# Rescheduling of the even layer's index scoring, top-k rounds and attention pairs, with double-buffered attention probabilities

A Trainium2 kernel in raw Bass, reviewed for correctness before it was run.

## The reference

~~~python
import math
import jax, jax.numpy as jnp
from jax import lax
import numpy as np
D_MODEL = 1024
BATCH = 1
SEQ = 512
DEPTH = 2
N_EVEN = (DEPTH + 1) // 2
N_ODD = DEPTH // 2
D_FF = 256 * ((8 * D_MODEL // 3 + 255) // 256)
NORM_EPS = 1e-6
SC_WIDTH = D_MODEL // 2
SC_KERNEL = 3
ATT_HEAD_DIM = 64
ATT_HEADS = D_MODEL // 128
ATT_WIDTH = ATT_HEADS * ATT_HEAD_DIM
IDX_HEADS = D_MODEL // 128
IDX_DIM = ATT_HEAD_DIM
TOPK_MAX = 256
Q_BLOCK = 128
EV_MIX_WIDTH = SC_WIDTH + ATT_WIDTH
EV_PROJ = 3 * SC_WIDTH + 3 * ATT_WIDTH + IDX_HEADS * IDX_DIM + IDX_DIM + IDX_HEADS
DN_HEAD_DIM = 128
DN_HEADS = D_MODEL // 128
DN_WIDTH = DN_HEADS * DN_HEAD_DIM
DN_KERNEL = 4
CHUNK = 64
OD_PROJ = 4 * DN_WIDTH + 2 * DN_HEADS
ROPE_THETA = 500000.0
ROPE_DIM = ATT_HEAD_DIM // 4
kernel_name = "hybrid_conv_dsa_gdn_macaron"
def rmsnorm(x, gain):
    xf = x.astype(jnp.float32)
    y = xf * lax.rsqrt(jnp.mean(xf * xf, axis=-1, keepdims=True) + NORM_EPS)
    return (y * gain.astype(jnp.float32)).astype(x.dtype)
def l2norm(x):
    xf = x.astype(jnp.float32)
    return (xf * lax.rsqrt(jnp.sum(xf * xf, axis=-1, keepdims=True) + NORM_EPS)).astype(x.dtype)
def split_cols(t, sizes):
    return jnp.split(t, np.cumsum(sizes)[:-1].tolist(), axis=-1)
def swiglu(h, w_gate, w_up, w_down):
    return (jax.nn.silu(h @ w_gate) * (h @ w_up)) @ w_down
def rope_tables(positions):
    inv_freq = ROPE_THETA ** (-jnp.arange(0, ROPE_DIM, 2, dtype=jnp.float32) / ROPE_DIM)
    ang = positions.astype(jnp.float32)[..., None] * inv_freq
    return jnp.cos(ang), jnp.sin(ang)
def apply_partial_rope(x, cos, sin):
    half = ROPE_DIM // 2
    c = cos[:, :, None, :].astype(x.dtype)
    s = sin[:, :, None, :].astype(x.dtype)
    x1, x2, rest = x[..., :half], x[..., half:ROPE_DIM], x[..., ROPE_DIM:]
    return jnp.concatenate([x1 * c - x2 * s, x2 * c + x1 * s, rest], axis=-1)
def causal_depthwise_conv(u, w):
    width, seq = w.shape[0], u.shape[1]
    up = jnp.pad(u, ((0, 0), (width - 1, 0), (0, 0)))
    out = up[:, 0:seq] * w[0]
    for j in range(1, width):
        out = out + up[:, j:j + seq] * w[j]
    return out
def dsa_attention(q, k, v, q_idx, k_idx, w_idx, top_k):
    bsz, seq, heads, hd = q.shape
    n_blocks = seq // Q_BLOCK
    key_pos = jnp.arange(seq, dtype=jnp.int32)
    scale = hd ** -0.5
    gather = jax.vmap(lambda t, i: t[i])
    def blocks(t):
        return jnp.moveaxis(t.reshape((bsz, n_blocks, Q_BLOCK) + t.shape[2:]), 1, 0)
    def one_block(args):
        start, qb, qib, wb = args
        tpos = start + jnp.arange(Q_BLOCK, dtype=jnp.int32)
        admissible = key_pos[None, :] <= tpos[:, None]
        score = jax.nn.relu(jnp.einsum('bthd,bsd->bths', qib, k_idx))
        score = jnp.einsum('bths,bth->bts', score, wb).astype(jnp.float32)
        score = jnp.where(admissible[None], score, -jnp.inf)
        _, sel = lax.top_k(score, top_k)
        k_sel = gather(k, sel)
        v_sel = gather(v, sel)
        logits = jnp.einsum('bthd,btkhd->bthk', qb, k_sel).astype(jnp.float32) * scale
        valid = (sel <= tpos[None, :, None])[:, :, None, :]
        probs = jax.nn.softmax(jnp.where(valid, logits, -jnp.inf), axis=-1).astype(v.dtype)
        return jnp.einsum('bthk,btkhd->bthd', probs, v_sel)
    starts = jnp.arange(n_blocks, dtype=jnp.int32) * Q_BLOCK
    out = lax.map(one_block, (starts, blocks(q), blocks(q_idx), blocks(w_idx)))
    return jnp.moveaxis(out, 0, 1).reshape(bsz, seq, heads * hd)
def conv_sparse_attn_mixer(h, cos, sin, w_in, conv_w, w_out, top_k):
    bsz, seq, _ = h.shape
    parts = split_cols(h @ w_in, [SC_WIDTH] * 3 + [ATT_WIDTH] * 3 + [IDX_HEADS * IDX_DIM, IDX_DIM, IDX_HEADS])
    sc_b, sc_c, sc_x, q, k, v, q_idx, k_idx, w_idx = parts
    y_conv = sc_b * causal_depthwise_conv(sc_c * sc_x, conv_w)
    q = apply_partial_rope(q.reshape(bsz, seq, ATT_HEADS, ATT_HEAD_DIM), cos, sin)
    k = apply_partial_rope(k.reshape(bsz, seq, ATT_HEADS, ATT_HEAD_DIM), cos, sin)
    v = v.reshape(bsz, seq, ATT_HEADS, ATT_HEAD_DIM)
    q_idx = apply_partial_rope(q_idx.reshape(bsz, seq, IDX_HEADS, IDX_DIM), cos, sin)
    k_idx = apply_partial_rope(k_idx[:, :, None, :], cos, sin)[:, :, 0]
    w_idx = w_idx * (IDX_HEADS * IDX_DIM) ** -0.5
    y_attn = dsa_attention(q, k, v, q_idx, k_idx, w_idx, top_k)
    return jnp.concatenate([y_conv, y_attn], axis=-1) @ w_out
def gated_delta_rule(q, k, v, g, beta):
    bsz, seq, heads, dk = q.shape
    dv = v.shape[-1]
    n_chunks = seq // CHUNK
    def chunks(t):
        t = jnp.moveaxis(t, 2, 1).astype(jnp.float32)
        return t.reshape(t.shape[:2] + (n_chunks, CHUNK) + t.shape[3:])
    q, k, v, g, beta = (chunks(t) for t in (q, k, v, g, beta))
    g = jnp.cumsum(g, axis=-1)
    causal = jnp.tril(jnp.ones((CHUNK, CHUNK), dtype=bool))
    strict = jnp.tril(jnp.ones((CHUNK, CHUNK), dtype=bool), k=-1)
    diff = g[..., :, None] - g[..., None, :]
    decay = jnp.where(causal, jnp.exp(jnp.where(causal, diff, 0.0)), 0.0)
    k_beta = k * beta[..., None]
    a_mat = jnp.where(strict, jnp.einsum('bhnid,bhnjd->bhnij', k_beta, k) * decay, 0.0)
    eye = jnp.eye(CHUNK, dtype=jnp.float32)
    t_inv = lax.linalg.triangular_solve(a_mat + eye, jnp.broadcast_to(eye, a_mat.shape),
                                        left_side=True, lower=True, unit_diagonal=True)
    u = jnp.einsum('bhnij,bhnjd->bhnid', t_inv, v * beta[..., None])
    w = jnp.einsum('bhnij,bhnjd->bhnid', t_inv, k_beta * jnp.exp(g)[..., None])
    intra = jnp.einsum('bhnid,bhnjd->bhnij', q, k) * decay
    q_dec = q * jnp.exp(g)[..., None]
    k_dec = k * jnp.exp(g[..., -1:] - g)[..., None]
    chunk_decay = jnp.exp(g[..., -1])
    xs = tuple(jnp.moveaxis(t, 2, 0) for t in (u, w, intra, q_dec, k_dec, chunk_decay))
    def step(state, inp):
        u_n, w_n, intra_n, q_n, k_n, d_n = inp
        v_new = u_n - jnp.einsum('bhcd,bhde->bhce', w_n, state)
        out = jnp.einsum('bhcd,bhde->bhce', q_n, state) + jnp.einsum('bhij,bhje->bhie', intra_n, v_new)
        state = state * d_n[..., None, None] + jnp.einsum('bhcd,bhce->bhde', k_n, v_new)
        return state, out
    state0 = jnp.zeros((bsz, heads, dk, dv), jnp.float32)
    _, out = lax.scan(step, state0, xs)
    out = jnp.moveaxis(out, 0, 2).reshape(bsz, heads, seq, dv)
    return jnp.moveaxis(out, 1, 2)
def gated_deltanet_mixer(h, w_in, conv_w, a_log, dt_bias, o_gain, w_out):
    bsz, seq, _ = h.shape
    qkv, z, b_raw, a_raw = split_cols(h @ w_in, [3 * DN_WIDTH, DN_WIDTH, DN_HEADS, DN_HEADS])
    qkv = jax.nn.silu(causal_depthwise_conv(qkv, conv_w))
    q, k, v = (t.reshape(bsz, seq, DN_HEADS, DN_HEAD_DIM) for t in jnp.split(qkv, 3, axis=-1))
    q = l2norm(q) * DN_HEAD_DIM ** -0.5
    k = l2norm(k)
    beta = jax.nn.sigmoid(b_raw.astype(jnp.float32))
    g = -jnp.exp(a_log.astype(jnp.float32)) * jax.nn.softplus(a_raw.astype(jnp.float32) + dt_bias.astype(jnp.float32))
    o = gated_delta_rule(q, k, v, g, beta).astype(h.dtype)
    o = rmsnorm(o, o_gain) * jax.nn.silu(z.reshape(bsz, seq, DN_HEADS, DN_HEAD_DIM))
    return o.reshape(bsz, seq, DN_WIDTH) @ w_out
def setup_inputs(seed: int = 0) -> dict:
    key = jax.random.key(seed)
    ks = jax.random.split(key, 16)
    f32 = jnp.float32
    def nrm(k, shape, fan_in):
        return jax.random.normal(k, shape, f32) * fan_in ** -0.5
    x = jax.random.normal(ks[0], (BATCH, SEQ, D_MODEL), f32)
    positions = jnp.broadcast_to(jnp.arange(SEQ, dtype=jnp.int32), (BATCH, SEQ))
    norm_gain = 1.0 + 0.02 * jax.random.normal(ks[1], (DEPTH, 3, D_MODEL), f32)
    ffn_w_gate = nrm(ks[2], (DEPTH, 2, D_MODEL, D_FF), D_MODEL)
    ffn_w_up = nrm(ks[3], (DEPTH, 2, D_MODEL, D_FF), D_MODEL)
    ffn_w_down = nrm(ks[4], (DEPTH, 2, D_FF, D_MODEL), D_FF)
    ev_w_in = nrm(ks[5], (N_EVEN, D_MODEL, EV_PROJ), D_MODEL)
    ev_conv_w = nrm(ks[6], (N_EVEN, SC_KERNEL, SC_WIDTH), SC_KERNEL)
    ev_w_out = nrm(ks[7], (N_EVEN, EV_MIX_WIDTH, D_MODEL), EV_MIX_WIDTH)
    od_w_in = nrm(ks[8], (N_ODD, D_MODEL, OD_PROJ), D_MODEL)
    od_conv_w = nrm(ks[9], (N_ODD, DN_KERNEL, 3 * DN_WIDTH), DN_KERNEL)
    od_a_log = jnp.log(jax.random.uniform(ks[10], (N_ODD, DN_HEADS), f32, 1.0, 16.0))
    dt = jnp.exp(jax.random.uniform(ks[11], (N_ODD, DN_HEADS), f32, math.log(1e-3), math.log(1e-1)))
    od_dt_bias = dt + jnp.log(-jnp.expm1(-dt))
    od_o_gain = 1.0 + 0.02 * jax.random.normal(ks[12], (N_ODD, DN_HEAD_DIM), f32)
    od_w_out = nrm(ks[13], (N_ODD, DN_WIDTH, D_MODEL), DN_WIDTH)
    final_gain = 1.0 + 0.02 * jax.random.normal(ks[14], (D_MODEL,), f32)
    return {"x": x, "positions": positions, "norm_gain": norm_gain,
            "ffn_w_gate": ffn_w_gate, "ffn_w_up": ffn_w_up, "ffn_w_down": ffn_w_down,
            "ev_w_in": ev_w_in, "ev_conv_w": ev_conv_w, "ev_w_out": ev_w_out,
            "od_w_in": od_w_in, "od_conv_w": od_conv_w, "od_a_log": od_a_log,
            "od_dt_bias": od_dt_bias, "od_o_gain": od_o_gain, "od_w_out": od_w_out,
            "final_gain": final_gain}
def reference(x, positions, norm_gain, ffn_w_gate, ffn_w_up, ffn_w_down, ev_w_in, ev_conv_w, ev_w_out,
              od_w_in, od_conv_w, od_a_log, od_dt_bias, od_o_gain, od_w_out, final_gain):
    top_k = min(TOPK_MAX, x.shape[1] // 4)
    cos, sin = rope_tables(positions)
    for layer in range(DEPTH):
        i = layer // 2
        x = x + 0.5 * swiglu(rmsnorm(x, norm_gain[layer, 0]), ffn_w_gate[layer, 0], ffn_w_up[layer, 0], ffn_w_down[layer, 0])
        h = rmsnorm(x, norm_gain[layer, 1])
        if layer % 2 == 0:
            x = x + conv_sparse_attn_mixer(h, cos, sin, ev_w_in[i], ev_conv_w[i], ev_w_out[i], top_k)
        else:
            x = x + gated_deltanet_mixer(h, od_w_in[i], od_conv_w[i], od_a_log[i], od_dt_bias[i], od_o_gain[i], od_w_out[i])
        x = x + 0.5 * swiglu(rmsnorm(x, norm_gain[layer, 2]), ffn_w_gate[layer, 1], ffn_w_up[layer, 1], ffn_w_down[layer, 1])
    return rmsnorm(x, final_gain)
_drawn_inputs = setup_inputs
def setup_inputs(seed=0):
    import zlib
    import numpy as np
    out = dict(_drawn_inputs(seed))
    spreads = {}
    factors = {}
    for name, (base, spread) in spreads.items():
        noise = np.random.default_rng([zlib.crc32(name.encode()), seed]).standard_normal(out[name].shape)
        drawn = base * np.exp(spread * noise) if base else spread * noise
        out[name] = __import__('jax').numpy.asarray(drawn.astype(out[name].dtype))
    for name, factor in factors.items():
        out[name] = (out[name] * factor).astype(out[name].dtype)
    return out
~~~

## The kernel before

This version passed the check below.

Parts that the change does not touch are left out, as marked.

~~~python
from contextlib import ExitStack
import numpy as np
import concourse.bass as bass
from concourse import mybir
F32 = mybir.dt.float32
F32R = mybir.dt.float32r
I32 = mybir.dt.int32
ALU = mybir.AluOpType
ACT = mybir.ActivationFunctionType
P = 128
D = 1024
T = 512
KT = D // P
TT = T // P
DFF = 2816
FT = DFF // P
HALF = FT // 2
NFFN = 4
EPS = 1e-6
HEADS = 8
HD = 64
TOPK = T // 4
ROUNDS = TOPK // 8
LEVELS = 7
NEG = -3.0e38
MARK = -3.3e38
SPLIT = -3.15e38
EV_UNITS = [("ik", 0)] + [("iq", m) for m in range(4)] + [("k", m) for m in range(4)] + [("q", m) for m in range(4)] \
    + [("v", m) for m in range(4)] + [(w, m) for m in range(4) for w in "cxb"]
OD_UNITS = [("ba", 0)] + [(w, h) for h in range(HEADS) for w in "kqv"] + [("z", h) for h in range(HEADS)]
ROPED = ("iq", "k", "q")
FFN_UNITS, FFN_STEPS = 2 * FT + 2 * KT, FT + KT
EV_N, EV_S = FFN_UNITS, FFN_STEPS
EVO_N, EVO_S = EV_N + len(EV_UNITS), EV_S + len(EV_UNITS)
F1_N, F1_S = EVO_N + KT, EVO_S + KT
F2_N, F2_S = F1_N + FFN_UNITS, F1_S + FFN_STEPS
OD_N, OD_S = F2_N + FFN_UNITS, F2_S + FFN_STEPS
ODO_N, ODO_S = OD_N + len(OD_UNITS), OD_S + len(OD_UNITS)
F3_N, F3_S = ODO_N + KT, ODO_S + KT
FFN_AT = [(0, 0), (F1_N, F1_S), (F2_N, F2_S), (F3_N, F3_S)]
N_END = F3_N + FFN_UNITS
# ... lines 42 to 46 left out
ODO0 = OD0 + len(OD_UNITS)
GU3 = ODO0 + KT
GU_ROW = [GU0, GU1, GU2, GU3]
ROWS8 = GU3 + 2 * FT
BLK = 16
BLOCKS = P // BLK
LOW = 4
UPPER = range(LOW + 1, LEVELS + 1)
CONSTS = ["ident", "ones", "tri", "neg_future", "rot", "dup", "dup_rot", "block", "block_eye"] + [f"level{l}" for l in UPPER]
def unit_width(n):
    for n0, _ in FFN_AT:
        if n0 + 2 * FT <= n < n0 + FFN_UNITS:
            return HALF * P
    return KT * P
PAIRS = HEADS // 2
def ev_extras():
    idx = [("idx", b, j) for b in range(1, TT) for j in range(PAIRS)]
    top = [("top", b, r) for b in range(1, TT) for r in range(ROUNDS)]
    out = {}
    for u in range(len(EV_UNITS)):
        for k in (3, 6):
            if u >= 8 and idx:
                out[u * KT + k] = [idx.pop(0)]
        for k in (2, 4, 5, 7) if 14 <= u < 18 else (2, 5, 7):
            if u >= 10 and top:
                out[u * KT + k] = [top.pop(0)]
    assert not idx and not top
    return out
POOL_UNIT = 4
ATT_SLOT = 17 * KT + 6
ATT_STEPS = {"logits": 0, "scale": 3, "turn": 5, "values": 8, "mix": 10}
def attention_slots():
    slots = len(EV_UNITS) * KT - ATT_SLOT - max(ATT_STEPS.values())
    out = {}
    for p in range(ATT_PAIRS):
        for step, at in ATT_STEPS.items():
            out.setdefault(ATT_SLOT + p * slots // ATT_PAIRS + at, []).append((step, p))
    for steps in out.values():
        steps.sort(key=lambda e: e[1])
    return out
STACK_LAG = 5
CHAIN1 = {"spread": -22, "decay": -18, "mask": -17, "tri": -15, "kk": -12, "amat": -11, "blocks": -10, "lvl5": -9,
          "qdec": -6, "lvl6": -5, "rows": -4, "rk": 4, "cv": 5, "gram": 6, "intra": 8, "kdec": 11, "lvl7": 6, "turn": 10, "y5": 12, "t5": 14,
          "y6": 16, "t6": 18, "y7": 20, "t7": 22}
CHAIN2 = {"new0": 2, "st0": 4, "ks1": 6, "new1": 8, "st1": 10, "ks2": 12, "new2": 14, "st2": 16, "ks3": 18, "new3": 20,
          "out": 22, "osquare": 23, "osum": 26, "orstd": 28, "fin": 31}
SOONEST = {"spread": 10, "decay": 11, "mask": 12, "tri": 13}
TURNED = ("turn", "y5", "t5", "y6", "t6", "y7", "t7")
RECURRED = ("new0", "st0", "ks1", "new1", "st1", "ks2", "new2", "st2", "ks3", "new3", "out")
LATER = {0: {**{n: 6 for n in TURNED}, **{n: 4 for n in RECURRED}, "kk": 2, "amat": 2, "blocks": 2, "gram": 1,
             "lvl7": -11, "osquare": 3, "osum": 2, "orstd": 1, "fin": 1}}
TAP_SLOTS = (2, 3, 4)
SILU_SLOT = {"k": 5, "q": 5, "v": 7}
FIRST = 4
BLK_TILE = 3
SP_BLOCKS, ACT_BLOCKS = range(5), range(5, BLOCKS)
def delta_slots():
    per = 3 * KT
    out = {}
    for g in range(HEADS):
        for behind, chain in ((2, CHAIN2), (1, CHAIN1)):
            for name, at in chain.items():
                slot = max(per * (g + behind) + FIRST + at, SOONEST.get(name, 0)) + LATER.get(g, {}).get(name, 0)
                out.setdefault(slot, []).append((g, name))
    for stages in out.values():
        stages.sort(key=lambda e: e[0])
    assert max(out) < 4 * HEADS * KT
    return out
LN_EXP, SILU = "natural_log_exp_and_others", "silu_and_others"
ACCS = KT - 1
HALF0 = KT * P // 2
P_STORES = (2, 5)
V_STORES = tuple(m for m in range(KT) if m not in P_STORES)
STORES = [(0, "v", 1), (1, "v", 2), (2, "p", 1), (3, "v", 3), (4, "v", 4), (6, "v", 5), (5, "p", 2), (7, "v", 6)]
UP = LEVELS - LOW
TU = 2 * UP
TM = 2 * UP - 1
N_SIDE = 17
IDX_PAIRS, ATT_PAIRS = (TT - 1) * PAIRS, TT * PAIRS
STACKED = 16 * 4
# ... lines 127 to 133 left out
def pi_parts(value, count, bits=7):
    parts = []
    for _ in range(count):
        scale = 2.0 ** (np.floor(np.log2(value)) - bits + 1)
        parts.append(float(np.floor(value / scale) * scale))
        value -= parts[-1]
    return parts
def program(nc, A, out):
    with ExitStack() as ctx:
        def sem(name):
            return ctx.enter_context(nc.semaphore(name))
        def sb(name, shape, dt=F32):
            return nc.alloc_sbuf_tensor(name, [P] + shape, dt)
# ... lines 147 to 156 left out
        eps = sb("eps", [2])
        silu_g = sb("silu_g", [2, T])
        act_f = sb("act_f", [2, T])
        sq = sb("sq", [2, T])
        sq_acc = sb("sq_acc", [T])
        rstd = sb("rstd", [T])
        hf = sb("hf", [2, T])
        const = {name: consts[:, i, :] for i, name in enumerate(CONSTS)}
        region = nc.sbuf_base
# ... lines 166 to 169 left out
                self.at = region0
            def __call__(self, name, shape, dt=F32):
                t = nc.alloc_sbuf_tensor_at(name, [P] + shape, dt, offset=self.at)
                self.at += int(np.prod(shape)) * 4
                self.at = (self.at + 31) // 32 * 32
                assert self.at <= region_end, (name, self.at, region_end)
                return t
        ffn = Plan()
        a_hi, a_lo = ffn("a_hi", [FT, T], F32R), ffn("a_lo", [FT, T], F32R)
        ev = Plan()
        emix_hi, emix_lo = ev("emix_hi", [KT, T], F32R), ev("emix_lo", [KT, T], F32R)
        k_dup = ev("k_dup", [HEADS, 2, T], F32R)
        y_f = nc.alloc_sbuf_tensor_at("y_f", [P, 4, T], F32, offset=ev.at)
        cosT, sinT = ev("cosT", [T]), ev("sinT", [T])
        ik_dup = ev("ik_dup", [2, T], F32R)
        vtok = ev("vtok", [TT, 4, P])
        roped_in = hf
        cbuf, ubuf = ev("cbuf", [T]), sq_acc
        score3 = ev("score3", [T])
        score = {1: raw[:, 0, KT * P:KT * P + 2 * P], 2: raw[:, 1, KT * P:KT * P + 3 * P], 3: score3[:]}
        relu_s = sq
        probs = silu_g
        split_hl = (silu_g, act_f)
        probsT = ev("probsT", [2, TT, P])
        relu_of = (sq[:], probsT[:].rearrange("p e t c -> p e (t c)"))
        w_idx = ev("w_idx", [TT, HEADS])
        top8 = ev("top8", [8])
        amax, asum = ev("amax", [2]), ev("asum", [2])
        amax_n, arcp = ev("amax_n", [2]), ev("arcp", [2])
        ev_conv = ev("ev_conv", [4, 3])
        def stack(kind, h):
            return (emix_hi, emix_lo)[h % 2][:, (0 if kind == "iq" else 4) + h // 2, :]
        od = Plan()
        omix_hi, omix_lo = od("omix_hi", [KT, T], F32R), od("omix_lo", [KT, T], F32R)
        o_n = nc.alloc_sbuf_tensor_at("o_n", [P, KT, T], F32, offset=region0 + KT * T * 4)
        qc, kc, vc = od("qc", [3, T]), od("kc", [3, T]), od("vc", [2, T])
        g_b = silu_g[:, 0, :].rearrange("p (t c) -> p t c", t=TT)
        e_row = od("e_row", [TT, P])
        g_row = od("g_row", [P])
        dec_t, dec = od("dec_t", [2, TT, P]), od("dec", [TT, P])
        a_mat = od("a_mat", [TT, P])
        b_low, b_top = od("b_lvl", [2, TT, P]), silu_g[:, 1, :].rearrange("p (t c) -> p t c", t=TT)
        b_lvl = {5: b_low[:, 0], 6: b_low[:, 1], 7: b_top}
        diag = act_f[:, 0, :].rearrange("p (t c) -> p t c", t=TT)
# ... lines 214 to 223 left out
        blk = nc.alloc_sbuf_tensor_at("blk", [P, TT, BLK, BLK], F32, offset=region0 + BLK_TILE * T * 4)
        pre = hf[:, 1, :]
        state, v_new = od("state", [2, P]), od("v_new", [2, P])
        g_tok, g_cum, neg_g = (od(n, [TT, HEADS]) for n in ("g_tok", "g_cum", "neg_g"))
# ... lines 228 to 233 left out
        prod = nc.alloc_psum_tensor("prod", [P, 4, T], F32)
        misc = nc.alloc_psum_tensor("misc", [P, 4, T], F32)
        blocks = nc.dram_tensor("blocks", (HEADS, BLOCKS, TT, BLK, BLK), F32).ap()
        g_rows = nc.dram_tensor("g_rows", (HEADS, TT, P), F32).ap()
# ... lines 238 to 260 left out
        att_hi, att_ready = sem("att_hi"), sem("att_ready")
        turned, probsT_ready, pv_done, y_taken = sem("turned"), sem("probsT_ready"), sem("pv_done"), sem("y_taken")
        tap_done, conv_done, act_done = sem("tap_done"), sem("conv_done"), sem("act_done")
        ba_turned, ba_tok_in, gate_exp = sem("ba_turned"), sem("ba_tok_in"), sem("gate_exp")
# ... lines 265 to 279 left out
        def conv_dst(kind, h):
            return {"q": qc[:, h % 3, :], "k": kc[:, h % 3, :], "v": vc[:, h % 2, :]}.get(kind)
        def conv_channel(kind, h):
            return "qkv".index(kind) * HEADS + h
        block = ctx.enter_context(nc.Block())
        extras = ev_extras()
        att_slots = attention_slots()
        od_slots = delta_slots()
        @block.sync
        def _(sp):
# ... lines 290 to 320 left out
            sp.dma_start(freq[:], A["freq"]).then_inc(ev_in, 16)
            sp.dma_start(hf[:, 1, :].bitcast(I32), A["pos"].broadcast_to([P, T])).then_inc(ev_in, 16)
            ffn_loads(0, 4)
            for u in range(4):
# ... lines 325 to 383 left out
        def _(pe):
# ... lines 385 to 473 left out
            def ev_extra_pe(slot):
                for kind, b, j in extras.get(slot, []):
                    if kind == "idx":
                        idx_pe(b, j)
            def ev_side_pe(u):
# ... lines 479 to 502 left out
                if p == 0:
                    pe.wait_ge(roped, N_SIDE)
                    pe.wait_ge(stacked[0], 6 * STACKED)
                    pe.wait_ge(stacked[1], 6 * STACKED)
                else:
                    pe.wait_ge(masked, p)
                w = (b + 1) * P
                for e in range(2):
                    for part in range(2):
                        ins = pe.matmul(prod[:, 1 + 2 * e, 0:w], stack("q", 2 * j + e)[:, b * P:(b + 1) * P],
                                        k_dup[:, 2 * j + e, part, 0:w], start=part == 0, stop=part == 1)
                ins.then_inc(logit_mm, 1)
            def att_turn(p):
                b = p // PAIRS
                pe.wait_ge(probs_ready, p + 1)
                if p == 0:
                    pe.wait_ge(relu_done, IDX_PAIRS)
                else:
                    pe.wait_ge(probsT_ready, p)
                for e in range(2):
                    for c in range(b + 1):
                        ins = pe.transpose(misc[:, 1 + e, c * P:(c + 1) * P], probs[:, e, c * P:(c + 1) * P],
                                           const["ident"])
                ins.then_inc(turned, 1)
            def att_pv(p):
                b, j = p // PAIRS, p % PAIRS
                pe.wait_ge(probsT_ready, p + 1)
                if p >= 1:
                    pe.wait_ge(y_taken, p)
                for c in range(b + 1):
                    ins = pe.matmul(misc[:, 3, 0:2 * P].rearrange("p (e c) -> p e c", e=2), vtok[:, c, j, :],
                                    probsT[:, :, c, :], start=c == 0, stop=c == b)
                ins.then_inc(pv_done, 1)
            def att_pe(step, q):
                if step == "logits":
                    att_logits(q)
                elif step == "turn":
                    att_turn(q)
                elif step == "values":
                    att_pv(q)
            for u in range(len(EV_UNITS)):
                s = EV_S + u
                bank_free(s)
                if u == 0:
                    first_unit(1, EV_N, prod[:, 2 * (s % 2), :])
                    continue
                def between(k, u=u):
                    if u == 1 and k == 0:
                        square_sum(1)
                    for step, q in att_slots.get(u * KT + k, []):
                        att_pe(step, q)
                    if k == (7 if u == 1 else 3):
                        ev_side_pe(u - 1)
                    ev_extra_pe(u * KT + k)
                unit(EV_N + u, prod[:, 2 * (s % 2), :], 0, h_act, True, True, between=between)
            out_pe(EVO_N, EVO_S, lambda k: (emix_hi[:, k, :], emix_lo[:, k, :]),
                   lambda k: pe.wait_ge(emix_ready, k + 1) if k < 4 else pe.wait_ge(att_ready, k - 3))
            ffn_pe(1)
            ffn_pe(2)
            def prep_pe(j):
                if j == 2:
                    pe.wait_ge(evac, OD_S + 1)
                    pe.wait_ge(rstd_ready, 5)
                    for t in range(TT):
                        ins = pe.matmul(misc[:, 0, t * 16:(t + 1) * 16], hf[:, 0, t * P:(t + 1) * P],
                                        const["ident"][:, 0:16], start=True, stop=True)
                    ins.then_inc(ba_turned, 1)
                if j == 9:
                    pe.wait_ge(g_ready, 1)
                    pe.matmul(misc[:, 1, 0:TT * HEADS], const["tri"], g_tok[:].rearrange("p t h -> p (t h)"),
                              start=True, stop=True).then_inc(gcum_mm, 1)
                    pe.matmul(misc[0:TT * HEADS, 2, 0:P], g_tok[:].rearrange("p t h -> p (t h)"), const["tri"],
                              start=True, stop=True).then_inc(gcum_mm, 1)
# ... lines 576 to 579 left out
            M = [tiles(misc[:, i, :]) for i in range(4)]
            X = [tiles(prod[:, i, :]) for i in (1, 3)]
# ... lines 582 to 587 left out
            def stage_pe(g, name):
# ... lines 589 to 604 left out
                elif name == "gram":
# ... lines 606 to 613 left out
                    ins.then_inc(gram_mm, 1)
                elif name == "turn":
                    pe.wait_ge(t_made, g + 1)
                    pe.wait_ge(gram_used, 2 * g + 1)
# ... lines 618 to 671 left out
            for u in range(len(OD_UNITS)):
# ... lines 673 to 677 left out
                def between(k, u=u):
# ... lines 679 to 681 left out
                    prep_pe(slot)
                    for g, name in od_slots.get(slot, []):
                        stage_pe(g, name)
                unit(OD_N + u, prod[:, 2 * (s % 2), :], 0, h_act, True, True, between=between)
# ... lines 686 to 693 left out
        def _(act):
# ... lines 695 to 699 left out
            def split(n, i=0):
# ... lines 701 to 705 left out
                w = unit_width(n)
                act.activation(w_hi[:, n % 2, 0:w], raw[:, n % 4, 0:w], ACT.Copy).then_inc(hi_ready, 1)
            def tile(r, m, ready, count):
                if m == KT - 1:
# ... lines 710 to 713 left out
            def hi(r, m):
                if r < 6:
                    act.activation(h_hi[:, m, :], x[:, m, :], ACT.Copy, scale=gains[:, r, m:m + 1])\
                        .then_inc(hhi_ready, 1)
            def square(r, m):
# ... lines 719 to 721 left out
            def norm(r):
                act.wait_ge(sum_done, r + 1)
                link(act.activation(rstd[:], misc[:, 0, :], ACT.Ln, bias=eps[:, 0:1], scale=1.0 / D))
                act.activation(rstd[:], rstd[:], ACT.Exp, scale=-0.5).then_inc(rstd_ready, 1)
            def ffn_act(f):
                n0, s0 = FFN_AT[f]
                def pair(i, tail=False, peeled=False):
                    for u in range(4):
# ... lines 730 to 737 left out
                        if u % 2 == 1:
                            act.wait_ge(a_scaled, FT * f + u // 2 + 1 + 2 * sem_i)
                            dst = a_hi[:, jj, :] if jj is not None else \
                                a_hi[:, bass.ds(i * 2 + u // 2, 1), :].rearrange("p a c -> p (a c)")
                            act.activation(dst, act_f[:, s % 2, :], ACT.Copy).then_inc(ahi_ready, 1)
                        else:
                            act.wait_ge(gate_scaled, FT * f + u // 2 + 1 + 2 * sem_i)
                            act.activation(silu_g[:, s % 2, :], silu_g[:, s % 2, :], ACT.Silu).then_inc(silu_done, 1)
                split(n0 + 2)
                norm(norm_of(f))
# ... lines 748 to 760 left out
            for k in range(KT):
                act.wait_ge(x_in[k], 16)
                hi(0, k)
                if k < 2:
                    a = slice(k * HALF0, (k + 1) * HALF0)
                    act.wait_ge((half_in, raw_in[0])[k], 16)
                    act.activation(w_hi[:, 0, a], raw[:, 0, a], ACT.Copy).then_inc((half_hi, hi_ready)[k], 1)
                if k == KT - 1:
                    split(1)
            for k in range(KT):
                square(0, k)
            ffn_act(0)
            split(EV_N + 2)
            norm(1)
            act.wait_ge(ang_ready, 1)
            for i in range(2):
                act.activation((sinT, cosT)[i][:], hf[:, i, :], ACT.Sin).then_inc(trig_ready, 1)
            def ev_extra_act(slot):
                for kind, b, j in extras.get(slot, []):
                    if kind == "idx":
                        p, w = (b - 1) * PAIRS + j, (b + 1) * P
                        act.wait_ge(idx_mm, p + 1)
                        if p >= 2:
                            act.wait_ge(idx_added, 2 * (p - 1))
                        act.activation(relu_of[p % 2][:, :, 0:w], misc[:, 1:3, 0:w], ACT.Relu).then_inc(relu_done, 1)
            def att_act(step, p):
                b, j = p // PAIRS, p % PAIRS
                w = (b + 1) * P
                if step == "logits":
                    act.wait_ge(masked, p + 1)
                    if p >= 1:
                        act.wait_ge(turned, p)
                    for e in range(2):
                        ins = act.activation(probs[:, e, 0:w], relu_s[:, e, 0:w], ACT.Exp, bias=amax_n[:, e:e + 1],
                                             accum_out=asum[:, e:e + 1])
                    ins.then_inc(exp_done, 1)
                elif step == "scale":
                    act.wait_ge(arcp_ready, p + 1)
                    for e in range(2):
                        ins = act.activation(probs[:, e, 0:w], probs[:, e, 0:w], ACT.Copy, scale=arcp[:, e:e + 1])
                    ins.then_inc(probs_ready, 1)
                elif step == "turn":
                    act.wait_ge(turned, p + 1)
                    if p >= 1:
                        act.wait_ge(pv_done, p)
                    else:
                        act.wait_ge(idx_added, 2 * IDX_PAIRS)
                    act.activation(probsT[:].rearrange("p e t c -> p e (t c)")[:, :, 0:w], misc[:, 1:3, 0:w], ACT.Copy)\
                        .then_inc(probsT_ready, 1)
                elif step == "values":
                    act.wait_ge(pv_done, p + 1)
                    for e in range(2):
                        r = slice(HD * e, HD * e + HD)
                        ins = act.activation(y_f[r, j, b * P:(b + 1) * P], misc[r, 3, e * P:(e + 1) * P], ACT.Copy)
                    ins.then_inc(y_taken, 1)
                    if b == TT - 1:
                        act.wait_ge(y_taken, p + 1)
                        act.activation(emix_hi[:, 4 + j, :], y_f[:, j, :], ACT.Copy).then_inc(att_hi, 1)
            for u in range(1, len(EV_UNITS) + 1):
                kind, m = EV_UNITS[u - 1]
                for k in range(KT):
                    for step, q in att_slots.get(u * KT + k, []):
                        att_act(step, q)
                    if k == 0 and u > 1:
                        split(EV_N + u + 1)
                    if k == 3 and kind == "b":
                        act.wait_ge(y_conv, m + 1)
                        act.activation(emix_hi[:, m, :], act_f[:, m % 2, :], ACT.Copy).then_inc(emhi, 1)
                    ev_extra_act(u * KT + k)
                    if k == KT - 1 and (kind == "ik" or kind in ROPED):
                        act.wait_ge(roped, u)
                        pair = split_hl[(u - 1) % 2]
                        hi_of = ik_dup[:, 0, :] if kind == "ik" else pair[:, 0, :].bitcast(F32R)
                        act.activation(hi_of, pair[:, 1, :], ACT.Copy).then_inc(rhi_ready, 1)
            for m in range(KT):
                split(EVO_N + m + 2)
# ... lines 837 to 841 left out
            def prep_act(j):
                if j == 4:
                    act.wait_ge(ba_tok_in, 1)
                    act.activation(beta[:], ba_tok[:, :, 0:HEADS], ACT.Exp, scale=-1.0).then_inc(gate_exp, 1)
                    act.wait_ge(ba_tok_in, 2)
                    link(act.activation(gt1[:], gt1[:], ACT.Exp, scale=-1.0))
                    link(act.activation(gt1[:], gt1[:], ACT.Ln, bias=1.0))
                    act.activation(alog[:], alog[:], ACT.Exp).then_inc(gate_exp, 1)
                if j == 10:
                    act.wait_ge(g_cum_in, 1)
                    act.activation(beg[:], g_cum[:], ACT.Exp).then_inc(gate_exp, 1)
            M = [tiles(misc[:, i, :]) for i in range(4)]
            X = [tiles(prod[:, i, :]) for i in (1, 3)]
            def stage_act(g, name):
                i = g % 2
                if name == "spread" and g == 0:
                    act.wait_ge(g_ready, 1)
                    act.activation(g_b[:], g_tok[:, :, 0:1].broadcast_to([P, TT, P]), ACT.Copy).then_inc(gb_ready, 1)
                elif name == "decay":
                    if g == 0:
# ... lines 862 to 869 left out
                    row = g_b if g else M[0]
                    act.activation(e_row[:], row[:], ACT.Exp).then_inc(e_row_ready, 1)
                    for t in range(TT):
                        ins = act.activation(dec[:, t, :], row[:, t, :], ACT.Abs, bias=neg_g[:, t, g:g + 1])
                    ins.then_inc(dif_ready, 1)
                elif name == "mask":
                    act.wait_ge(e_row_ready, g + 1)
                    if g >= 3:
                        act.wait_ge(state_ready, (TT - 1) * (g - 2))
                    act.activation(e_last[:, g % 3], e_row[:, :, P - 1:P], ACT.Copy)
                    act.wait_ge(dif_ready, g + 1)
                    act.activation(dec[:], dec[:], ACT.Exp, scale=-1.0).then_inc(dec_exp, 1)
                elif name == "blocks":
                    act.wait_ge(a_made, g + 1)
                    for b in ACT_BLOCKS:
                        act.dma_start(blocks[g, b].rearrange("t k j -> k t j"), diagonal(b)).then_inc(blk_out, 16)
                elif name == "rk":
# ... lines 887 to 889 left out
                    link(act.activation(rk[:], rk2[:], ACT.Ln))
                    act.activation(rk[:], rk[:], ACT.Exp, scale=0.5).then_inc(rk_ready, 1)
                elif name == "gram":
                    act.wait_ge(gram_mm, g + 1)
                    act.wait_ge(v_col_ready, g + 1)
                    for t in range(TT):
                        ins = act.activation(v_beta[:, i, t, :], M[3][:, t, :], ACT.Copy, scale=v_col[:, t, g:g + 1])
                    ins.then_inc(vb_ready, 1)
                elif name == "turn":
                    act.wait_ge(t_turned, g + 1)
                    act.activation(u_inv[:, i], M[1], ACT.Copy).then_inc(tu_ready, 1)
                elif name[0] == "y":
                    l = int(name[1:])
                    act.wait_ge(y_mm, UP * g + l - LOW)
                    act.activation(y_lvl[:], M[3], ACT.Copy).then_inc(y_ready, 1)
                    if l > LOW + 1:
                        act.wait_ge(t_mm, TM * g + 2 * (l - LOW) - 2)
                        tm, tt = (half_blocks(m, l - 1, 0) for m in (t_inv[:], M[1]))
                        act.activation(tm, tt, ACT.Copy).then_inc(tu_ready, 1)
                elif name == "osquare":
                    if g >= 1:
                        act.wait_ge(o_sq, g)
                    act.activation(sq[:, 0, :], qc[:, g % 3, :], ACT.Square, scale=float(P * EPS ** 0.5))
                    act.wait_ge(out_mm, TT * (g + 1))
                    act.activation(sq[:, 1, :], prod[:, 1, :], ACT.Square).then_inc(o_squares, 1)
                elif name == "orstd":
                    act.preload_act_table_set(LN_EXP)
                    act.wait_ge(o_sum, g + 1)
                    link(act.activation(act_f[:, 1, :], misc[:, 0, :], ACT.Ln, bias=eps[:, 1:2], scale=1.0 / P))
                    act.activation(act_f[:, 1, :], act_f[:, 1, :], ACT.Exp, scale=-0.5).then_inc(o_rstd, 1)
            for u in range(1, len(OD_UNITS) + 1):
                kind, h = OD_UNITS[u - 1]
                dst = conv_dst(kind, h)
                for k in range(KT):
# ... lines 924 to 929 left out
                    if k == 2 and kind == "z":
                        act.wait_ge(evac, OD_S + u)
                        act.activation(hf[:, h % 2, :], hf[:, h % 2, :], ACT.Silu).then_inc(act_done, 1)
                    if k == 5 and kind == "z":
                        act.wait_ge(gated, h + 1)
                        act.activation(omix_hi[:, h, :], act_f[:, 0, :], ACT.Copy).then_inc(ohi, 1)
                    if k == 1 and kind in "qkv":
                        act.wait_ge(evac, OD_S + u)
                        act.activation(dst, pre, ACT.Copy, scale=od_conv[:, conv_channel(kind, h), 3:4]).then_inc(tap_done, 1)
                    if kind in "qkv" and k == SILU_SLOT[kind]:
                        act.wait_ge(conv_done, u - 1)
# ... lines 941 to 947 left out
        def _(dve):
# ... lines 949 to 960 left out
            def lo(r, m):
                dve.wait_ge(hhi_ready, 8 * r + m + 1)
                dve.scalar_tensor_tensor(h_lo[:, m, :], x[:, m, :], gains[:, r, m:m + 1], h_hi[:, m, :].bitcast(F32),
                                         ALU.mult, ALU.subtract).then_inc(h_ready, 1)
            def residual(m, s, n_units, scale):
                dve.wait_ge(unit_done, n_units)
                dve.scalar_tensor_tensor(x[:, m, :], prod[:, 2 * (s % 2), :], scale, x[:, m, :], ALU.mult, ALU.add)\
# ... lines 968 to 1045 left out
            ffn_dve(0)
            def ev_extra_dve(items):
                for kind, b, j in items:
                    w = (b + 1) * P
                    sc = score[b][:, 0:w]
                    if kind == "idx":
                        p = (b - 1) * PAIRS + j
                        dve.wait_ge(relu_done, p + 1)
# ... lines 1054 to 1091 left out
            def att_dve(step, p):
                b, j = p // PAIRS, p % PAIRS
                w = (b + 1) * P
                if step == "logits":
                    dve.wait_ge(logit_mm, p + 1)
                    if p >= 1:
                        dve.wait_ge(exp_done, p)
                    mask = score[b][:, 0:w] if b else const["neg_future"]
                    for e in range(2):
                        ins = dve.tensor_tensor_reduce(relu_s[:, e, 0:w], prod[:, 1 + 2 * e, 0:w], mask, HD ** -0.5,
                                                       NEG, ALU.add, ALU.max, amax[:, e:e + 1])
                    link(ins)
                    dve.tensor_scalar(amax_n[:], amax[:], -1.0, None, ALU.mult).then_inc(masked, 1)
                elif step == "scale":
                    dve.wait_ge(exp_done, p + 1)
                    dve.reciprocal(arcp[:], asum[:]).then_inc(arcp_ready, 1)
                elif step == "mix" and b == TT - 1:
                    dve.wait_ge(att_hi, j + 1)
                    dve.tensor_tensor(emix_lo[:, 4 + j, :], y_f[:, j, :], emix_hi[:, 4 + j, :].bitcast(F32), ALU.subtract)\
                        .then_inc(att_ready, 1)
            def ev_finish(u, k):
# ... lines 1113 to 1141 left out
                        split(EV_N + u + 2)
                elif kind == "c" and k == 2:
                    dve.wait_ge(evac, EV_S + u + 1)
                    link(dve.tensor_tensor(cbuf[:], cbuf[:], rstd[:], ALU.mult))
                elif kind == "x" and k == 2:
                    dve.wait_ge(evac, EV_S + u + 1)
                    if m == 0:
                        dve.wait_ge(conv_in, 16)
                    link(dve.tensor_scalar(cbuf[:], ubuf[:], ev_conv[:, m, 2:3], None, ALU.mult))
                elif kind == "x" and k in (4, 6):
                    j = k // 2 - 1
                    link(dve.scalar_tensor_tensor(cbuf[:, j:T], ubuf[:, 0:T - j], ev_conv[:, m, 2 - j:3 - j],
                                                  cbuf[:, j:T], ALU.mult, ALU.add))
                elif kind == "b" and k == 2:
                    dve.wait_ge(evac, EV_S + u + 1)
                    dve.tensor_tensor(act_f[:, m % 2, :], act_f[:, m % 2, :], rstd[:], ALU.mult).then_inc(y_conv, 1)
                elif kind == "b" and k == 5:
                    dve.wait_ge(emhi, m + 1)
                    dve.tensor_tensor(emix_lo[:, m, :], act_f[:, m % 2, :], emix_hi[:, m, :].bitcast(F32), ALU.subtract)\
                        .then_inc(emix_ready, 1)
                    dve.wait_ge(emix_ready, m + 1)
                elif k == (7 if u == 0 else 5):
                    ev_side_dve(u)
            for u in range(1, len(EV_UNITS) + 1):
                for k in range(KT):
                    for step, q in att_slots.get(u * KT + k, []):
                        att_dve(step, q)
                    ev_finish(u - 1, k)
                    ev_extra_dve([e for e in extras.get(u * KT + k - 1, []) if e[0] == "idx"])
                    ev_extra_dve([e for e in extras.get(u * KT + k, []) if e[0] == "top"])
            dve.wait_ge(lo_ready, EVO_N + 2)
            for m in range(KT):
                split(EVO_N + m + 2)
                residual(m, EVO_S + m, EVO_N + m + 1, 1.0)
                lo(2, m)
            ffn_dve(1)
            ffn_dve(2)
            def bc(ap):
                return ap.unsqueeze(1).broadcast_to([P, TT, HEADS])
            def prep_dve(j):
                if j == 4:
                    dve.wait_ge(ba_turned, 1)
                    dve.wait_ge(od_in, 16 * 4)
                    dve.tensor_copy(ba_tok[:], misc[:, 0, 0:TT * 16].rearrange("p (t c) -> p t c", t=TT))\
                        .then_inc(ba_tok_in, 1)
                    dve.wait_ge(ba_tok_in, 1)
                    link(dve.tensor_tensor(gt2[:], ba_tok[:, :, HEADS:2 * HEADS], bc(dtb[:]), ALU.add))
                    dve.scalar_tensor_tensor(gt1[:], gt2[:], -1.0, gt2[:], ALU.mult, ALU.max).then_inc(ba_tok_in, 1)
                    dve.wait_ge(ba_tok_in, 2)
                    link(dve.tensor_scalar(gt2[:], gt2[:], 0.0, None, ALU.max))
# ... lines 1192 to 1208 left out
            M = [tiles(misc[:, i, :]) for i in range(4)]
# ... lines 1210 to 1213 left out
            X = [tiles(prod[:, i, :]) for i in (1, 3)]
# ... lines 1215 to 1279 left out
            def od_finish(u, k):
                kind, h = OD_UNITS[u]
                bank = prod[:, 2 * ((OD_S + u) % 2), :]
                if k == 0:
                    dve.wait_ge(unit_done, OD_N + u + 1)
                    if u == 0:
                        dve.wait_ge(rstd_ready, 5)
                        dve.wait_ge(od_in, 16 * 4)
                    dst = {"ba": hf[:, 0, :], "z": hf[:, h % 2, :]}.get(kind, pre)
                    dve.tensor_tensor(dst, bank, rstd[:], ALU.mult).then_inc(evac, 1)
                elif k == 1:
                    split(OD_N + u + 2)
                elif kind == "z" and k == 4:
                    dve.wait_ge(act_done, 3 * HEADS + h + 1)
                    dve.wait_ge(on_ready, h + 1)
                    dve.tensor_tensor(act_f[:, 0, :], hf[:, h % 2, :], o_n[:, h, :], ALU.mult).then_inc(gated, 1)
                elif kind == "z" and k == 7:
                    dve.wait_ge(ohi, h + 1)
# ... lines 1298 to 1414 left out
def shape_constants():
# ... lines 1416 to 1423 left out
    c = {
# ... lines 1425 to 1427 left out
        "dup_rot": np.where(i < HD, np.tile(rot[:, :HD], (1, 2)), 0.0),
# ... lines 1429 to 1437 left out
def kernel(x, positions, norm_gain, ffn_w_gate, ffn_w_up, ffn_w_down, ev_w_in, ev_conv_w, ev_w_out,
# ... lines 1439 to 1472 left out
    inputs = {
        "x": x.reshape(T, KT, P).transpose(2, 1, 0), "pos": positions.reshape(1, T), "w8": w8, "wd": wd, "gains": gains,
        "consts": shape_constants(), "eps": np.tile(np.array([[EPS, EPS * EPS * P]], np.float32), (P, 1)), "freq": rope_frequencies(),
# ... lines 1476 to 1481 left out
    for name, a in inputs.items():
        arrays[f"in_{name}"] = np.ascontiguousarray(a)
        aps[name] = nc.dram_tensor(f"in_{name}", a.shape, mybir.dt.from_np(a.dtype), kind="ExternalInput").ap()
    out = nc.dram_tensor("out", (D, T), F32, kind="ExternalOutput").ap()
# ... lines 1486 to 1489 left out
~~~

## The change

The change starts the index scoring and the top-k rounds one projection unit earlier and begins the attention pairs one slot sooner. It gives the steps within a pair more room. Probabilities alternate between `silu_g` and `hf`, so the exponentials of one pair need not wait for the transposes of the pair just before it. The Vector engine collects index scores three slots after they are produced (`SCORE_LAG`), and the rotary side work of the second unit moves to the end of its slot group, so that engines stall less on each other.

~~~diff
--- before.py
+++ after.py
@@ -64,18 +64,18 @@
     top = [("top", b, r) for b in range(1, TT) for r in range(ROUNDS)]
     out = {}
     for u in range(len(EV_UNITS)):
         for k in (3, 6):
-            if u >= 8 and idx:
+            if u >= 7 and idx:
                 out[u * KT + k] = [idx.pop(0)]
         for k in (2, 4, 5, 7) if 14 <= u < 18 else (2, 5, 7):
-            if u >= 10 and top:
+            if u >= 9 and top:
                 out[u * KT + k] = [top.pop(0)]
     assert not idx and not top
     return out
 POOL_UNIT = 4
-ATT_SLOT = 17 * KT + 6
-ATT_STEPS = {"logits": 0, "scale": 3, "turn": 5, "values": 8, "mix": 10}
+ATT_SLOT = 17 * KT + 5
+ATT_STEPS = {"logits": 0, "scale": 3, "turn": 7, "values": 10, "mix": 12}
 def attention_slots():
     slots = len(EV_UNITS) * KT - ATT_SLOT - max(ATT_STEPS.values())
     out = {}
     for p in range(ATT_PAIRS):
@@ -84,8 +84,9 @@
     for steps in out.values():
         steps.sort(key=lambda e: e[1])
     return out
 STACK_LAG = 5
+SCORE_LAG = 3
 CHAIN1 = {"spread": -22, "decay": -18, "mask": -17, "tri": -15, "kk": -12, "amat": -11, "blocks": -10, "lvl5": -9,
           "qdec": -6, "lvl6": -5, "rows": -4, "rk": 4, "cv": 5, "gram": 6, "intra": 8, "kdec": 11, "lvl7": 6, "turn": 10, "y5": 12, "t5": 14,
           "y6": 16, "t6": 18, "y7": 20, "t7": 22}
 CHAIN2 = {"new0": 2, "st0": 4, "ks1": 6, "new1": 8, "st1": 10, "ks2": 12, "new2": 14, "st2": 16, "ks3": 18, "new3": 20,
@@ -187,9 +188,9 @@
         cbuf, ubuf = ev("cbuf", [T]), sq_acc
         score3 = ev("score3", [T])
         score = {1: raw[:, 0, KT * P:KT * P + 2 * P], 2: raw[:, 1, KT * P:KT * P + 3 * P], 3: score3[:]}
         relu_s = sq
-        probs = silu_g
+        probs = (silu_g, hf)
         split_hl = (silu_g, act_f)
         probsT = ev("probsT", [2, TT, P])
         relu_of = (sq[:], probsT[:].rearrange("p e t c -> p e (t c)"))
         w_idx = ev("w_idx", [TT, HEADS])
@@ -520,9 +521,9 @@
                 else:
                     pe.wait_ge(probsT_ready, p)
                 for e in range(2):
                     for c in range(b + 1):
-                        ins = pe.transpose(misc[:, 1 + e, c * P:(c + 1) * P], probs[:, e, c * P:(c + 1) * P],
+                        ins = pe.transpose(misc[:, 1 + e, c * P:(c + 1) * P], probs[p % 2][:, e, c * P:(c + 1) * P],
                                            const["ident"])
                 ins.then_inc(turned, 1)
             def att_pv(p):
                 b, j = p // PAIRS, p % PAIRS
@@ -550,9 +551,9 @@
                     if u == 1 and k == 0:
                         square_sum(1)
                     for step, q in att_slots.get(u * KT + k, []):
                         att_pe(step, q)
-                    if k == (7 if u == 1 else 3):
+                    if k == (7 if u <= 2 else 3):
                         ev_side_pe(u - 1)
                     ev_extra_pe(u * KT + k)
                 unit(EV_N + u, prod[:, 2 * (s % 2), :], 0, h_act, True, True, between=between)
             out_pe(EVO_N, EVO_S, lambda k: (emix_hi[:, k, :], emix_lo[:, k, :]),
@@ -787,18 +788,19 @@
                 b, j = p // PAIRS, p % PAIRS
                 w = (b + 1) * P
                 if step == "logits":
                     act.wait_ge(masked, p + 1)
-                    if p >= 1:
-                        act.wait_ge(turned, p)
+                    if p >= 2:
+                        act.wait_ge(turned, p - 1)
                     for e in range(2):
-                        ins = act.activation(probs[:, e, 0:w], relu_s[:, e, 0:w], ACT.Exp, bias=amax_n[:, e:e + 1],
+                        ins = act.activation(probs[p % 2][:, e, 0:w], relu_s[:, e, 0:w], ACT.Exp, bias=amax_n[:, e:e + 1],
                                              accum_out=asum[:, e:e + 1])
                     ins.then_inc(exp_done, 1)
                 elif step == "scale":
                     act.wait_ge(arcp_ready, p + 1)
                     for e in range(2):
-                        ins = act.activation(probs[:, e, 0:w], probs[:, e, 0:w], ACT.Copy, scale=arcp[:, e:e + 1])
+                        probs_e = probs[p % 2][:, e, 0:w]
+                        ins = act.activation(probs_e, probs_e, ACT.Copy, scale=arcp[:, e:e + 1])
                     ins.then_inc(probs_ready, 1)
                 elif step == "turn":
                     act.wait_ge(turned, p + 1)
                     if p >= 1:
@@ -1159,16 +1161,16 @@
                     dve.wait_ge(emhi, m + 1)
                     dve.tensor_tensor(emix_lo[:, m, :], act_f[:, m % 2, :], emix_hi[:, m, :].bitcast(F32), ALU.subtract)\
                         .then_inc(emix_ready, 1)
                     dve.wait_ge(emix_ready, m + 1)
-                elif k == (7 if u == 0 else 5):
+                elif k == (7 if u <= 1 else 5):
                     ev_side_dve(u)
             for u in range(1, len(EV_UNITS) + 1):
                 for k in range(KT):
                     for step, q in att_slots.get(u * KT + k, []):
                         att_dve(step, q)
                     ev_finish(u - 1, k)
-                    ev_extra_dve([e for e in extras.get(u * KT + k - 1, []) if e[0] == "idx"])
+                    ev_extra_dve([e for e in extras.get(u * KT + k - SCORE_LAG, []) if e[0] == "idx"])
                     ev_extra_dve([e for e in extras.get(u * KT + k, []) if e[0] == "top"])
             dve.wait_ge(lo_ready, EVO_N + 2)
             for m in range(KT):
                 split(EVO_N + m + 2)
~~~

## The check

The check is the build for the chip, then a run in the instruction-level simulator with its race detector on. The run must end, and the outputs must be finite and agree with the reference within bounds. The ways it can end:

A. it passes
B. a data race: two accesses to the same memory (SBUF, PSUM or DRAM) that nothing orders, a PSUM bank conflict among them
C. a semaphore race: a wait that different increments can meet, or an increment or clear that is not ordered with a wait and can change what the wait sees
D. deadlock or hang: instructions wait on each other for ever, whether the build finds the cycle, the simulator stops, or the run times out
E. NaN or inf turns up in an output or on the way
F. wrong values: finite, but they differ from the reference by more than the check allows
G. a read of memory that was never written or still holds another tile's data, or an access out of bounds
H. the build refuses the kernel: no space, an operand or instruction that the hardware rules do not allow, or a check of the builder such as low-precision accumulation
I. the chip stops the program with an error

## The review, before the run

**Extras.** There are 12 idx items, at u = 7..12, and 48 top rounds, from u = 9 to slot 189 (u = 23, k = 5).
- Block 1's last idx sits at slot 70. With lag 3 the Vector engine adds it at slot 73, and the first top round is at slot 74. Safe, by one slot.
- Top rounds end at slots 114, 146 and 189. Attention for blocks 1, 2 and 3 starts at 160, 180 and 200. Safe.
- The relu of pair p waits `idx_added >= 2*(p-1)`, so it needs pair p-2, whose PE slot is eight earlier and which DVE adds five slots before. No cycle from the lag.
- The `idx_pe` entry waits are not shown. Stack DMAs for the iq units must finish early enough for `split_hl` to be reused two units later, so u = 7 looks reachable.

**Probabilities.** `probs[p % 2]` was last read by the transposes of pair p-2, and `turned >= p-1` covers exactly those.
- `hf` is first written for p = 1, at slot 145. The last v unit's transposes come earlier in PE order than the logits matmuls that lead to `masked >= 2`. The c, x and b code that is shown does not use `hf`.
- `asum` and `arcp` stay single. `scale` of p (base+3) precedes `logits` of p+1 (base+4 or +5) on ScalarE, and `scale` waits `arcp_ready`. Safe.
- `relu_s` and `amax_n` are still guarded by `exp_done`. `misc[:, 1:3]` is guarded by `probsT_ready`, `probsT` by `pv_done`, and `misc[:, 3]` by `y_taken`.
- The bases are `141 + p*79//16` and the last step is at slot 227, inside PE's range. Slot 148 holds `turn` of pair 0 and `scale` of pair 1, and the sort by p puts the older pair first.

**Side work of unit 1.** PE and DVE both move it to u = 2, k = 7. ScalarE waits `roped` there at k = 7, as it already did for unit 0. Consistent.

**Start of attention: least trust.** `ATT_SLOT` goes from `17 * KT + 6` = 142 to `17 * KT + 5` = 141, which is u = 17, k = 5.

PE at slot 141 runs `att_logits(0)`, which begins with `pe.wait_ge(roped, N_SIDE)`, where N_SIDE = 17. `roped` counts one per side unit: ScalarE's `act.wait_ge(roped, u)` for unit u-1 shows this. There are 1 ik, 4 iq, 4 k, 4 q and 4 v units, so the 17th increment belongs to unit 16, the last v unit.

That unit's PE side work is at u = 17, k = 3. Its DVE side is reached through `elif k == (7 if u <= 1 else 5): ev_side_dve(u)`, inside `ev_finish(16, 5)`, which is also slot 141. The body of `ev_side_dve` is left out. Still, the ScalarE loop shows no such increment, and GpSimd cannot read PSUM (the Trainium skill, "PSUM — Partial Sum Buffer"), so the copy of the turned v should be DVE's.

The DVE loop body is ordered `att_dve(step, q)`, then `ev_finish(u - 1, k)`. At slot 141 DVE first executes `att_dve("logits", 0)`, whose first instruction is `dve.wait_ge(logit_mm, 1)`. Only PE's `att_logits(0)` gives that increment, and PE stands at `roped >= 17` with the count at 16. The increment to 17 is behind DVE's own wait in the same in-order stream.

PE therefore waits for DVE and DVE for PE. ScalarE joins them at `masked >= 1`. With the old slot 142, `ev_finish(16, 5)` ran one slot before the logits wait, so the old value was the earliest safe one. Only an unseen earlier branch that does v's side work before k = 5 would break this cycle.

**Shapes and numerics.** `hf` and `silu_g` are both `[2, T]` F32, and the arithmetic is unchanged. No new operand forms appear.

Chances: A 14%, B 5%, C 2%, D 75%, E 1%, F 1%, G 1%, H 1%, I 0%.

Forecast: D

## The result

The version deadlocked.

~~~text
DeadlockException: Deadlock detected!
simulate(): machine quiescent with 33 timeline(s) still parked — deadlock:
  core 0 I-11812: parked on SemWait { wait: SyncWait { sync_type: semaphore, id: 117, ant_name: Some("hi_ready"), wait_mode: sem_ge_imm, wait_value: Some(80), wait_reg: None }, receive_overhead_ns: 35 }
  core 0 I-11814: parked on DeviceAcquire { device: Engine { engine: Pool, component: WAIT_STAGE }, role: OTHER, parts: DeviceParts { mask: 65535, mode: 0 } }
  core 0 I-11816: parked on DeviceAcquire { device: Engine { engine: Pool, component: WAIT_STAGE }, role: OTHER, parts: DeviceParts { mask: 65535, mode: 0 } }
  core 0 I-11818: parked on DeviceAcquire { device: Engine { engine: Pool, component: WAIT_STAGE }, role: OTHER, parts: DeviceParts { mask: 65535, mode: 0 } }
  core 0 I-11820: parked on DeviceAcquire { device: Engine { engine: Pool, component: WAIT_STAGE }, role: OTHER, parts: DeviceParts { mask: 65535, mode: 0 } }
  core 0 I-11822: parked on DeviceAcquire { device: Engine { engine: Pool, component: WAIT_STAGE }, role: OTHER, parts: DeviceParts { mask: 65535, mode: 0 } }
  core 0 I-11824: parked on DeviceAcquire { device: Engine { engine: Pool, component: WAIT_STAGE }, role: OTHER, parts: DeviceParts { mask: 65535, mode: 0 } }
  core 0 I-11826: parked on DeviceAcquire { device: Engine { engine: Pool, component: WAIT_STAGE }, role: OTHER, parts: DeviceParts { mask: 65535, mode: 0 } }
  core 0 I-11828: parked on DeviceAcquire { device: Engine { engine: Pool, component: WAIT_STAGE }, role: OTHER, parts: DeviceParts { mask: 65535, mode: 0 } }
  core 0 I-12701: parked on DeviceAcquire { device: Engine { engine: DVE, component: WAIT_STAGE }, role: OTHER, parts: DeviceParts { mask: 65535, mode: 0 } }
  core 0 I-12702: parked on DeviceAcquire { device: Engine { engine: DVE, component: WAIT_STAGE }, role: OTHER, parts: DeviceParts { mask: 65535, mode: 0 } }
  core 0 I-2313: parked on SemWait { wait: SyncWait { sync_type: semaphore, id: 141, ant_name: Some("roped"), wait_mode: sem_ge_imm, wait_value: Some(17), wait_reg: None }, receive_overhead_ns: 12 }
  core 0 I-334: parked on SemWait { wait: SyncWait { sync_type: semaphore, id: 118, ant_name: Some("lo_ready"), wait_mode: sem_ge_imm, wait_value: Some(80), wait_reg: None }, receive_overhead_ns: 0 }
  core 0 I-7847: parked on DeviceAcquire { device: Engine { e
~~~

## The repair

A later version passed the same check. Against the failing version:

~~~diff
--- before.py
+++ after.py
@@ -67,19 +67,19 @@
         for k in (3, 6):
             if u >= 7 and idx:
                 out[u * KT + k] = [idx.pop(0)]
         for k in (2, 4, 5, 7) if 14 <= u < 18 else (2, 5, 7):
             if u >= 9 and top:
                 out[u * KT + k] = [top.pop(0)]
     assert not idx and not top
     return out
 POOL_UNIT = 4
-ATT_SLOT = 17 * KT + 5
+ATT_SLOT = 17 * KT + 7
 ATT_STEPS = {"logits": 0, "scale": 3, "turn": 7, "values": 10, "mix": 12}
 def attention_slots():
     slots = len(EV_UNITS) * KT - ATT_SLOT - max(ATT_STEPS.values())
     out = {}
     for p in range(ATT_PAIRS):
         for step, at in ATT_STEPS.items():
             out.setdefault(ATT_SLOT + p * slots // ATT_PAIRS + at, []).append((step, p))
     for steps in out.values():
         steps.sort(key=lambda e: e[1])
~~~

## Why

**Fault.** The line is `ATT_SLOT = 17 * KT + 5`. With KT = 8 it puts `logits` of pair 0 at slot 141, that is u = 17, k = 5. The side work of unit 16 on the Vector engine falls in the same slot.

**Counts.** `EV_UNITS` opens with one ik, four iq, four k, four q and four v units. Unit 16 is therefore ("v", 3), the last of the `N_SIDE = 17` side units, and, at one increment per side unit, `roped` reaches 17 only after its side work.

**Code order on TensorE.**
- At slot 139 (u = 17, k = 3), `between` calls `ev_side_pe(16)`.
- At slot 141 it calls `att_logits(0)`, which runs `pe.wait_ge(roped, N_SIDE)`. Only after that come the matmuls that end in `ins.then_inc(logit_mm, 1)`.

**Code order on VectorE.** Within one slot the loop runs `att_dve(step, q)` first and `ev_finish(u - 1, k)` second.
- At slot 141, `att_dve("logits", 0)` begins with `dve.wait_ge(logit_mm, p + 1)`, which is 1.
- `ev_finish(16, 5)` comes behind it and reaches `ev_side_dve(16)` through `elif k == (7 if u <= 1 else 5):`.

TensorE waits for the 17th `roped`, which VectorE would bring about later in its stream. VectorE waits for the first `logit_mm`, which TensorE would give later in its own. Neither moves.

**The message.** I-2313, parked on `roped` with `wait_value: Some(17)`, fits the wait in `att_logits(0)`. ScalarE's `act.wait_ge(roped, u)` cannot be it, because at u = 17 the unit is a v and the branch is not taken.

The `hi_ready` wait for 80 is a consequence. EV_N is 60, and at u = 17, k = 0 ScalarE runs `split(EV_N + u + 1)`, unit 78, which brings the count to 79 at one increment per unit. Unit 79 is split at u = 18, k = 0, slot 144. ScalarE stops before that, at slot 141, on `act.wait_ge(masked, p + 1)`. The wait for `lo_ready` at 80 also concerns unit 79, and the parked Pool and DVE instructions stand in line behind earlier waits.

**Repair.** The only changed line is `ATT_SLOT = 17 * KT + 7`, slot 143. VectorE now runs `ev_finish(16, 5)` at slot 141, two slots before its `logit_mm` wait. `roped` can reach 17, and TensorE's wait at slot 143 can be met. The repair removes the cycle and does not merely hide it.

The other edits stay in the passing version: the earlier idx and top items, the wider `ATT_STEPS`, `SCORE_LAG`, the alternating `probs`, and the later side work for unit 1. None of them alone causes the hang.

**Not settled.**
- The message is cut off before any `logit_mm` or `masked` wait, so the VectorE and ScalarE ends of the cycle come from the code.
- The body of `ev_side_dve` and the first branches of `ev_finish` are left out, so the exact instruction that gives the 17th `roped` is not seen.
- The order of the slots says that `17 * KT + 6` would also break this cycle, as it did before the change. With the new `ATT_STEPS` that value is not run.

## On a chip

It would also hang on a chip: each engine stands at a semaphore wait whose increment lies behind the other engine's wait. This rests on the code order and on the Trainium skill's "Debugging Trainium Hangs", which lists unsatisfiable semaphore waits among the causes of kernel hangs. The run would be expected to end in an execution timeout; no chip run is shown.

## The review in hindsight

The review forecast D and named the cycle that the message and the repair bear out.

The deciding step was to turn `ATT_SLOT` into slot 141 and then read the order inside one slot of the VectorE loop: "At slot 141 DVE first executes `att_dve("logits", 0)`", with `ev_finish(16, 5)` behind it. Counting the side units to 17 tied TensorE's `roped` wait to that same slot. The `wait_value: Some(17)` on `roped` agrees with it, and so does a repair that moves only `ATT_SLOT`.

It inferred that the missing `roped` increment depends on VectorE's side work, and it said that an unseen earlier branch could break the cycle. That reservation was fair, since those lines are left out.

The lines of the alternating `probs`, the score lag and the moved side work of unit 1, which it passed as safe, are unchanged in the version that passed; some of the slots of the attention pairs that it listed move with `ATT_SLOT`.

Its remark that the old slot 142 was the earliest safe one follows from the slot order. The repair went to 143, so 142 with the new step offsets remains not run.

## What to carry to other kernels

When a hand-made schedule moves a step by even one slot, list for each engine what it runs in that slot and in which order. Then check that no wait stands ahead of work in the same stream that the awaited engine itself needs before it can give the awaited increment. Two pieces of work in the same slot run in the order in which the loop body issues them, so check that order against what the other engines wait for. In a deadlock report, look first for a wait whose value is a full count, here `roped` at 17, and treat later pipeline waits such as `hi_ready` as possible consequences.
